# A change to a kernel

A Trainium2 kernel in raw Bass. Each change is traced through the code before it is run; then its result is given, and at the end why.

## The inputs

From the reference program:

~~~python
D_MODEL = 1024
BATCH = 1
SEQ = 512
DEPTH = 1
DEC_BATCH = 8
DEC_SEQ = 8
PAST_LEN = 1024
PAGE_SIZE = 128
MIX_WIDTH = D_MODEL
ATTN_WIDTH = MIX_WIDTH // 2
LRU_WIDTH = MIX_WIDTH - ATTN_WIDTH
N_HEADS = 4
V_DIM = ATTN_WIDTH // N_HEADS
QK_DIM = V_DIM // 2
N_LRU_BLOCKS = 8
LRU_BLOCK = LRU_WIDTH // N_LRU_BLOCKS
CONV_W = 4
LRU_C = 8.0
IN_WIDTH = 3 * ATTN_WIDTH + 2 * LRU_WIDTH
N_GROUPS = 4
EXPERTS_PER_GROUP = 8
N_EXPERTS = N_GROUPS * EXPERTS_PER_GROUP
TOP_K = 2
D_EXPERT = D_MODEL // 4
Q_BLOCK = 128
LN_EPS = 1e-5
DEEPNORM_ALPHA = (2 * DEPTH) ** 0.25
DEEPNORM_BETA = (8 * DEPTH) ** -0.25
kernel_name = 'hymba_diffattn_rglru_hmoe_step'
F32 = jnp.float32
~~~

The reference program's inputs, by name, type and shape:

~~~text
x_prompt: float32 [1, 512, 1024]
x_sample: float32 [8, 8, 1024]
cache_k: float32 [1, 80, 128, 4, 128]
cache_v: float32 [1, 80, 128, 4, 128]
state_h: float32 [1, 8, 512]
state_conv: float32 [1, 8, 3, 512]
page_table: int32 [8, 8]
w_in: float32 [1, 1024, 2560]
lambda_q1: float32 [1, 64]
lambda_k1: float32 [1, 64]
lambda_q2: float32 [1, 64]
lambda_k2: float32 [1, 64]
subln_g: float32 [1, 128]
conv_w: float32 [1, 4, 512]
conv_b: float32 [1, 512]
w_rg_a: float32 [1, 8, 64, 64]
b_rg_a: float32 [1, 8, 64]
w_rg_x: float32 [1, 8, 64, 64]
b_rg_x: float32 [1, 8, 64]
lru_lambda: float32 [1, 512]
w_out: float32 [1, 1024, 1024]
ln1_g: float32 [1, 1024]
ln1_b: float32 [1, 1024]
w_group_router: float32 [1, 1024, 4]
b_group_router: float32 [1, 4]
w_expert_router: float32 [1, 1024, 32]
b_expert_router: float32 [1, 32]
w_gate_e: float32 [1, 32, 1024, 256]
w_up_e: float32 [1, 32, 1024, 256]
w_down_e: float32 [1, 32, 256, 1024]
ln2_g: float32 [1, 1024]
ln2_b: float32 [1, 1024]
~~~

## The kernel

This version passes the check below. Parts that the changes do not touch are left out, as marked.

~~~python
from contextlib import ExitStack
import concourse.bass as bass
from concourse import mybir
F32, I32 = mybir.dt.float32, mybir.dt.int32
BF16, F16 = mybir.dt.bfloat16, mybir.dt.float16
ALU, ACT, AX = mybir.AluOpType, mybir.ActivationFunctionType, mybir.AxisListType
P = 128
D, SEQ, NB, SD, PAST, PAGE = 1024, 512, 8, 8, 1024, 128
NPG = PAST // PAGE
TS = NB * SD
T = SEQ + TS
NT = (T + P - 1) // P
KD = D // P
NH, W = 4, 512
IN_W = 5 * W
NBLK, BLK = 8, 64
HALF = T // 2
XSEG = SEQ + 3
SSEG = SD + 3
XLW = XSEG + NB * SSEG
NG, EPG, NE, FE = 4, 8, 32, 256
CAP = 64
RING = 3
FIRST_X = 3
PAIR0 = NE // 2
PAIRS = PAIR0 + 9
NPAIR = PAIRS + 1
ROUND0, ROUNDS = PAIR0 // RING, PAIRS // RING
TAB0 = 2 * RING * (ROUND0 - 1)
NEXTRA = 2 * PAIRS - NE
I_PAIRS, I_TAB = 0, 1
I_FULL = I_TAB + 2 * PAIRS - TAB0
I_REST, I_PREV = I_FULL + 1, I_FULL + RING
MOREQ = 8
SPARE = 2048
ALPHA, EPS, LRU_C = 2.0 ** 0.25, 1e-5, 8.0
LAM_INIT = 0.8 - 0.6
NEG = -1e30
GUW, DW = 2 * KD * FE, 2 * D
TILEW = GUW + DW
A_XT = 0
A_V = 0
A_XL = 4608
A_LRU = A_XL + 4 * XLW + 4
A_TMP = A_XL
A_KT, A_PE, A_PT, A_V1 = A_XL, A_XL + 4 * 1152, A_XL + 6 * 1152, A_XL + 7 * 1152
A_VN = 18560
A_BD = A_VN + NT * W
A_STG = A_BD + 2 * 4 * P
A_MSK = A_STG + 4 * W
A_WIN = 2 * 2 * TILEW
A_CAT = A_WIN + 2 * KD * W
A_KN = A_CAT + KD * T
A_QD = A_KN + NH * T
A_MOE = RING * 2 * TILEW
A_X1T = A_MOE
A_QZ = A_QD + NB * NH * 32
A_RT = A_X1T + KD * T
A_X = A_QZ + NH * 2 * SEQ
A_MORE = A_X - 4 * D
A_LN = A_X + NT * D
A_SM = A_LN + 2 * D
A_END = 53180
DVE_SUMS = 2
def build(nc, A, O):
    es = ExitStack()
    with es:
        def sem(name):
            return es.enter_context(nc.semaphore(name))
        arena = es.enter_context(nc.sbuf_tensor("arena", [P, A_END], F32))
        ps = es.enter_context(nc.psum_tensor("ps", [P, 8, 512], F32))
        x1_dram = nc.dram_tensor("x1_rows", (2 * T, D), F32, kind="Internal").ap()
        y_rows = nc.dram_tensor("y_rows", (2 * T, D), F32, kind="Internal").ap()
        def area(at, *dims):
            n = 1
            for d in dims:
                n *= d
            v = arena[:, at:at + n]
            if len(dims) == 2:
                v = v.rearrange("p (a b) -> p a b", b=dims[1])
            if len(dims) == 3:
                v = v.rearrange("p (a b c) -> p a b c", b=dims[1], c=dims[2])
            return v
        top = [A_SM]
        def small(*dims):
            n = 1
            for d in dims:
                n *= d
            at = top[0]
            top[0] += n
            assert top[0] <= A_END, top[0]
            return area(at, *dims)
        rtop = [A_RT]
        def rtemp(*dims):
            n = 1
            for d in dims:
                n *= d
            at = rtop[0]
            rtop[0] += n
            assert rtop[0] <= A_X, rtop[0]
            return area(at, *dims)
        xT = area(A_XT, KD, T)
        win = [area(A_WIN + i * KD * W, KD, W) for i in range(2)]
# ... lines 104 to 112 left out
        A_SPARE = A_X
        assert A_SPARE + TILEW <= A_LN + D
        lng, lnb = area(A_LN, D), area(A_LN + D, D)
        kstage = area(A_STG, 2, W)
        rows_in = area(A_STG + 2 * W, W)
# ... lines 118 to 130 left out
        def pages(*parts):
            return [area(at + g * W, W) for at, n in parts for g in range(n)]
        kpages = [pages((A_WIN + NPG * W, 8)), pages((A_QZ + NH * SEQ, 4), (A_V1 + NPG * W, 3), (A_BD + W, 1)), pages((A_WIN, 8))]
        vpages = [pages((A_V1, 8)), pages((A_V, 8)), pages((A_KN, 4), (A_VN, 4))]
# ... lines 135 to 138 left out
        pT = area(A_PT, 9, P)
        osm = [area(A_STG + i * P, P) for i in range(2)]
        oTs = area(A_STG + 2 * P, NB, 32)
        oTq = area(A_STG + 2 * W, NB, 32)
        oTr = area(A_STG + 3 * W, NB, 32)
        wout = area(A_WIN, KD, D)
        x1T = area(A_X1T, KD, T)
        xg = [area(A_MOE, D), area(A_MORE, D), area(A_MORE + D, D)]
        xTm = area(A_MOE + D, KD, P)
        sg = [area(A_MOE + 2 * D + i * P, P) for i in range(2)]
        hid = [area(A_MOE + 2 * D + (2 + i) * P, P) for i in range(2)]
        hT = [area(A_MOE + 2 * D + (4 + i) * P, P) for i in range(2)]
        ysb = [area(at, D) for at in (A_MOE + 2 * D + 6 * P, A_MORE + 2 * D, A_MORE + 3 * D)]
        assert A_MOE + 2 * D + 6 * P + 2 * W <= A_MORE
        yg = area(0, NT, 2, D)
        diag = area(A_MOE, 2 * NT, P)
        out2 = area(2 * NT * D, NT, D)
        sqr = area(3 * NT * D, 2, D)
        assert (3 * NT + 2) * D <= A_MOE
        ident = small(P)
        qcur = small(NH, 32)
        prm = small(4, 40)
        ends = small(4, 36)
        cl = small(4, 4)
        g08 = small(1)
        lex = small(4, 1)
        parti, partf = small(1).bitcast(I32), small(1)
        sc = small(32)
        mx, sm, rc = small(2, 2, NH), small(2, 2, NH), small(2, 2, NH)
        st = small(12)
        mv = small(NT, 2)
# ... lines 170 to 174 left out
        icur, jcur = small(RING).bitcast(I32), small(RING).bitcast(I32)
        wgt = small(2, NT)
        nhalf = small(NT)
        pw = small(NT)
        ssum, nmean, ssq, rstd2 = [small(NT) for _ in range(4)]
        eps2 = small(1)
        wr, rbias = rtemp(KD, NG + NE), rtemp(NG + NE)
        run, more, before, upto = rtemp(NE), rtemp(NE), rtemp(NE), rtemp(NE)
# ... lines 183 to 190 left out
        L = rtemp(NT, NG + NE)
# ... lines 192 to 202 left out
        at = A_X1T + 2 * NT * P
        assert A_MOE + D <= at
        pairoh = area(at, 2 * NT, NPAIR)
        cmp8 = area(at + 2 * NT * NPAIR, 2 * NT, NPAIR)
# ... lines 207 to 209 left out
        at = A_RT - NEXTRA * (NE + 1)
        assert at >= A_MOE + 2 * D + 6 * P + 2 * W
        xsel, xexp = area(at, NEXTRA, NE), area(at + NEXTRA * NE, NEXTRA)
        assert RING == 3 and I_PREV < 48 and 2 * T // (CAP + 1) <= NEXTRA
# ... lines 214 to 241 left out
        s_lgt = sem("logits_psum")
        s_ln2 = sem("ln2_params_in")
        s_re = sem("route_exp_in"); s_rx = sem("route_exp"); s_oh = sem("choice_onehots"); s_rk = sem("ranks_psum")
        s_ab = sem("slot_onehots"); s_tab = sem("slot_table_psum"); s_idx = sem("slot_table_ready"); s_xinfo = sem("further_experts"); s_info = sem("routing_done")
        s_wgu = [[sem(f"w_gate_up{i}_{u}") for u in range(2)] for i in range(RING)]
        s_wd = [[sem(f"w_down{i}_{u}") for u in range(2)] for i in range(RING)]
        s_wsp = sem("spare_slot_weights");
        s_gi = sem("gather_index"); s_gx = [sem(f"rows_gathered{i}") for i in range(RING)]; s_xt = sem("rows_transposed")
        s_xa = sem("xTm_half0"); s_xd = sem("xTm_half1")
        s_gu = [sem(f"gate_up{i}") for i in range(2)]; s_sg = [sem(f"silu{i}") for i in range(2)]
        s_h = [sem(f"hidden{i}") for i in range(2)]; s_ht = [sem(f"hidden_T{i}") for i in range(2)]
        s_hc = [sem(f"hT_ready{i}") for i in range(2)]; s_y = sem("down")
        s_yc = sem("y_copied"); s_yd = [sem(f"y_stored{i}") for i in range(RING)]
        s_yi = sem("store_index")
        s_diag = sem("weights_on_diagonals"); s_yw = sem("rows_weighed")
        s_yg = [sem(f"y_gathered{i}") for i in range(NT)]
        s_mv2 = sem("ln2_mean"); s_sq2 = sem("ln2_squares")
        s_turn = sem("pool_turns"); s_sturn = sem("sync_turns")
        s_fin = sem("result_ready"); s_res = sem("result_stored")
        def rows(t):
            return P if t < NT - 1 else TS
        XL, GL, Q, K_, V_ = 3, 4, 0, 1, 2
        ORDER = [XL, Q, K_, V_, GL]
        w_in = A["w_in"][0]
        STEPS = []
        for i in range(NT - 1):
            n = min(NH, W // ((i + 1) * P))
            STEPS += [(i, range(h, h + n)) for h in range(0, NH, n)]
        ends_tile = [max(n for n, (j, _) in enumerate(STEPS) if j == i) for i in range(NT - 1)]
        def tile_ended(n, after):
            return ends_tile.index(n - after) if n - after in ends_tile else None
        def moe_pairs(engine):
            return engine.value_load(info[0:1, I_PAIRS:I_PAIRS + 1], min_val=PAIR0, max_val=PAIRS)
        def full_rounds(engine, further=0):
            return engine.value_load(info[0:1, I_FULL:I_FULL + 1], min_val=ROUND0, max_val=(PAIRS - further) // RING)
        def moe_size(engine):
            return full_rounds(engine), [engine.value_load(info[0:1, I_REST + n:I_REST + n + 1], min_val=0, max_val=1) for n in range(RING - 1)]
        block = es.enter_context(nc.Block())
        @block.sync
        def _(sp):
            def load_x(t):
                if t < NT - 1:
                    sp.dma_start(x[:, t, :], A["x_prompt"][0, t * P:(t + 1) * P, :]).then_inc(s_x[t], 16)
                else:
                    sp.dma_start(x[0:TS, t, :], A["x_sample"].rearrange("b s d -> (b s) d")).then_inc(s_x[t], 16)
            def load_w(n, cols, done):
                src = w_in[:, ORDER[n] * W:(ORDER[n] + 1) * W].rearrange("(k p) n -> p k n", p=P)
                sp.dma_start(win[n % 2][:, :, cols], src[:, :, cols]).then_inc(done, 16)
# ... lines 290 to 303 left out
            def keys(b):
                at = [sp.value_load(ptab[0:1, bass.ds(b * NPG + g, 1)], min_val=0, max_val=n_phys - 1) for g in range(NPG)]
                if b == 0:
                    sp.wait_ge(s_pj, 25)
                elif b == 1:
                    sp.wait_ge(s_ends, 1)
                elif b == 2:
                    sp.wait_ge(s_pj, 33)
                else:
                    sp.wait_ge(s_ktp[1], 4 * (b - 2))
                for g in range(NPG):
                    sp.dma_start(kpages[b % 3][g], ck[bass.ds(at[g] * PAGE, PAGE), :]).then_inc(s_kin[b % 3], 16)
# ... lines 316 to 330 left out
            def load_gate_up(e, at, done):
                sp.dma_start(arena[:, at:at + GUW // 2], wg[bass.ds(e * D, D), :].rearrange("(p k) f -> p (k f)", p=P)).then_inc(done, 16)
                sp.dma_start(arena[:, at + GUW // 2:at + GUW], wu[bass.ds(e * D, D), :].rearrange("(p k) f -> p (k f)", p=P)).then_inc(done, 16)
            def load_down(e, at, done):
                sp.dma_start(area(at, 2, D), wd[bass.ds(e * FE, FE), :].rearrange("(a p) d -> p a d", p=P)).then_inc(done, 16)
# ... lines 336 to 350 left out
            def next_pair(prev, slot, expert, parts=(0, 1)):
                experts = [expert(u) for u in range(2)]
                for u in parts:
                    sp.wait_ge(s_gu[u], RING * prev + slot + 1)
                    sp.sem_inc(s_sturn, 1)
                    load_gate_up(experts[u], (2 * slot + u) * TILEW, s_wgu[slot][u])
                for u in parts:
                    sp.wait_ge(s_y, RING * prev + slot + 1)
                    sp.sem_inc(s_sturn, 1)
                    load_down(experts[u], (2 * slot + u) * TILEW + GUW, s_wd[slot][u])
# ... lines 361 to 371 left out
            def from_table(prev, slot):
                next_pair(prev, slot, lambda u: sp.value_load(
                    info[0:1, bass.ds(2 * RING * (prev - (ROUND0 - 2)) + 2 * slot + u + I_TAB, 1)], min_val=0, max_val=NE - 1))
# ... lines 375 to 380 left out
            for slot in range(RING - 1):
                with sp.If(rest[slot] > 0):
                    from_table(sp.value_load(info[0:1, I_PREV:I_PREV + 1], min_val=ROUND0 - 1, max_val=(PAIRS - slot - 1) // RING - 1), slot)
            sp.dma_start(x[:, 0:NT - 1, :], x1_dram[0:SEQ].rearrange("(t p) d -> p t d", p=P)).then_inc(s_ln2, 16)
            sp.dma_start(x[0:TS, NT - 1, :], x1_dram[SEQ:T]).then_inc(s_ln2, 16)
            sp.dma_start(lng, A["ln2_g"][0:1, :].to_broadcast([P, D])).then_inc(s_ln2, 16)
            sp.dma_start(lnb, A["ln2_b"][0:1, :].to_broadcast([P, D])).then_inc(s_ln2, 16)
            for slot in range(RING):
                sp.wait_ge(s_yd[slot], 16 * full + 16 * rest[slot] if slot < RING - 1 else 16 * full)
            sp.sem_inc(s_sturn, 1)
            for t in range(NT):
                r = rows(t)
                sp.dma_start(yg[0:r, t], y_rows.rearrange("(k n) d -> n k d", k=2)[t * P:t * P + r]).then_inc(s_yg[t], 16)
            for t in range(NT):
                sp.wait_ge(s_fin, t + 1)
                if t < NT - 1:
                    sp.dma_start(O["y_prompt"][0, t * P:(t + 1) * P, :], out2[:, t, :]).then_inc(s_res, 16)
                else:
                    sp.dma_start(O["y_sample"].rearrange("b s d -> (b s) d"), out2[0:TS, t, :]).then_inc(s_res, 16)
            sp.wait_ge(s_res, 16 * NT)
        @block.gpsimd
        def _(q):
            def pool_link(ins, state=[0]):
                state[0] += 1
                ins.then_inc(s_pch, 1)
                q.wait_ge(s_pch, state[0])
# ... lines 407 to 440 left out
            def values(b, ready):
                at = [q.value_load(ptab[0:1, bass.ds(b * NPG + g, 1)], min_val=0, max_val=n_phys - 1) for g in range(NPG)]
                ready()
                for g_ in range(NPG):
                    q.dma_start(vpages[b % 3][g_], cv[bass.ds(at[g_] * PAGE, PAGE), :]).then_inc(s_vin[b % 3], 16)
            for t in range(NT):
# ... lines 447 to 449 left out
                else:
                    dst = O["k_sample"][0].rearrange("b s h d -> (b s) (h d)")
                q.dma_start(dst, kstage[0:rows(t), t % 2, :]).then_inc(s_kout[t % 2], 16)
            q.wait_ge(s_pev[0], 26)
            q.wait_ge(s_pev[1], 24)
# ... lines 455 to 458 left out
            def row_scale(i):
                q.wait_ge(s_var, i + 1)
                g.tensor_tensor(ss, ss, nhalf[:, 0:NH], ALU.pow).then_inc(s_rs, 1)
# ... lines 462 to 470 left out
            def query(b):
                q.wait_ge(s_sc, b)
                q.wait_ge(s_cst, 3)
                g.tensor_copy(qcur, qd[:, b, :, :] if isinstance(b, int) else
                              arena[:, bass.ds(A_QD + b * (NH * 32), NH * 32)].rearrange("p (h c) -> p h c", h=NH)).then_inc(s_qc, 1)
# ... lines 476 to 483 left out
            def tails_free():
                q.wait_ge(s_pvp, len(STEPS))
                q.wait_ge(s_dc, 2)
                q.wait_ge(s_out, 16 * 6)
# ... lines 488 to 499 left out
            def gather(slot, j):
                if isinstance(j, int):
                    q.sem_inc(s_gi, 1)
                    rows_at = idx[:, j:j + 1]
                else:
                    g.tensor_copy(icur[:, slot:slot + 1], idx[:, bass.ds(j, 1)]).then_inc(s_gi, 1)
                    q.wait_ge(s_gi, j + 1)
                    rows_at = icur[:, slot:slot + 1]
                q.sem_inc(s_turn, 1)
                q.indirect_dma_start(out=xg[slot], out_offset=None, in_=x1_dram, in_offset=bass.IndirectOffsetOnAxis(ap=rows_at, axis=0),
                                     bounds_check=2 * T - 1, oob_is_err=False).then_inc(s_gx[slot], 16)
            def next_gather(prev, slot):
                q.wait_ge(s_xt, 2 * (RING * prev + slot) + 2)
                q.wait_ge(s_gx[slot], 16 * prev + 16)
                q.wait_ge(s_info, 1)
                gather(slot, RING * prev + RING + slot)
            def store(r, slot):
# ... lines 517 to 528 left out
                q.indirect_dma_start(out=y_rows, out_offset=bass.IndirectOffsetOnAxis(ap=rows_at, axis=0), in_=ysb[slot], in_offset=None,
                                     bounds_check=2 * T - 1, oob_is_err=False).then_inc(s_yd[slot], 16)
            gather(0, 0)
            q.wait_ge(s_info, 1)
# ... lines 533 to 536 left out
            def last_full(further):
                return q.value_load(info[0:1, I_PREV:I_PREV + 1], min_val=ROUND0 - 1, max_val=(PAIRS - further) // RING - 1)
# ... lines 539 to 554 left out
        def o_transpose(pe, i):
            pe.wait_ge(s_on, i + 1)
            if i:
                pe.wait_ge(s_oe, i)
            for h in range(NH):
                last = nc.tensor.transpose(ps[:, 7, h * P:(h + 1) * P], osb[i % 2][:, h, :], ident)
            last.then_inc(s_ot, 1)
        @block.tensor
        def _(pe):
            mm, tr = nc.tensor.matmul, nc.tensor.transpose
            pe.wait_ge(s_cst, 1)
            def x_transpose(t):
                pe.wait_ge(s_x[t], 16)
                for half in range(2):
                    if t:
                        pe.wait_ge(s_xe[half], t)
                    for kk in range(4):
                        k = 4 * half + kk
                        last = tr(ps[:, 4 + half, kk * P:kk * P + rows(t)], x[0:rows(t), t, k * P:(k + 1) * P], ident[0:rows(t), 0:rows(t)])
                    last.then_inc(s_xtp, 1)
# ... lines 575 to 577 left out
            def bank_free():
                n = unit[0]
                unit[0] += 1
                if n >= 2:
                    pe.wait_ge(s_pev[n % 2], 2 * (n // 2))
                return 2 * (n % 2)
            def k_rows(t):
                if t >= 2:
                    pe.wait_ge(s_kc, t - 1)
                for h in range(NH):
                    last = tr(ps[0:rows(t), 4 + t % 2, h * P:(h + 1) * P], kTn[:, h, t * P:t * P + rows(t)], ident)
                last.then_inc(s_kt, 1)
# ... lines 590 to 647 left out
            def gate_half(c):
                m, h = c // 2, c % 2
                if c == 0:
                    pe.wait_ge(s_win[0], 80)
                else:
                    pe.wait_ge(s_pev[1], 24 + c)
                for k in range(KD):
                    last = mm(ps[:, 5, 0:HALF], win[0][:, k, m * P:(m + 1) * P], xT[:, k, h * HALF:(h + 1) * HALF], start=k == 0, stop=k == KD - 1)
                last.then_inc(s_pj, 1)
            def ends_rows():
                pe.wait_ge(s_pev[1], 32)
                pe.wait_ge(s_ends, 1)
                for t in range(4):
                    last = tr(ps[0:36, 5, t * P:(t + 1) * P], ends[:, t, :], ident)
                last.then_inc(s_endp, 1)
            def scores(n):
                i, heads = STEPS[n]
                w = (i + 1) * P
                if n >= 2:
                    pe.wait_ge(s_exp, n - 1)
                for j, h in enumerate(heads):
                    for m in range(2):
                        half = slice(64 * m, 64 * m + 64)
                        last = mm(ps[:, 2 * (n % 2) + m, j * w:(j + 1) * w], qs[half, h, i * P:(i + 1) * P], kTn[half, h, 0:w], start=True, stop=True)
                last.then_inc(s_sp, 1)
            def transposes(n):
                i, heads = STEPS[n]
                pe.wait_ge(s_w, n + 1)
                if n:
                    pe.wait_ge(s_wc, n)
                for kt in range(len(heads) * (i + 1)):
                    last = tr(ps[:, 4, kt * P:(kt + 1) * P], wdiff[n % 2][:, kt * P:(kt + 1) * P], ident)
                last.then_inc(s_wt, 1)
            def values(n):
                i, heads = STEPS[n]
                pe.wait_ge(s_wc, n + 1)
                if heads[0] == 0 and i:
                    pe.wait_ge(s_oc, i)
                for j, h in enumerate(heads):
                    for kt in range(i + 1):
                        at = j * (i + 1) + kt
                        last = mm(ps[:, 6, h * P:(h + 1) * P], wT[n % 2][:, at * P:(at + 1) * P], vn[:, kt, h * P:(h + 1) * P],
                                  start=kt == 0, stop=kt == i)
                last.then_inc(s_pvp, 1)
# ... lines 692 to 709 left out
            pe.wait_ge(s_wc, len(STEPS))
            def keys_transpose(b, u, g, first=False):
                if g == 0:
                    pe.wait_ge(s_kin[b % 3], 16 * NPG * (b // 3 + 1))
                if not (first and g < 2):
                    pe.wait_ge(s_ktc[g % 2], 4 * b + g // 2)
                for h in range(NH):
                    last = tr(ps[:, 3 + g % 2, h * P:(h + 1) * P], kpages[b % 3][g][:, h * P:(h + 1) * P], ident)
                last.then_inc(s_ktp[g % 2], 1)
            def sample_scores(b):
                pe.wait_ge(s_qc, b + 1)
                pe.wait_ge(s_ktc[0], 4 * b + 4)
                pe.wait_ge(s_ktc[1], 4 * b + 4)
                pe.wait_ge(s_exs, b)
                pe.wait_ge(s_cst, 3)
                for c in range(3):
                    for h in range(NH):
                        last = mm(ps[32 * h:32 * h + 32, c, 0:384], qcur[:, h, :], kT[:, h, c * 384:(c + 1) * 384], start=True, stop=True)
                last.then_inc(s_sc, 1)
            def probs_transpose(b, u, grp):
                k0, k1 = ((0, 4), (4, 8), (8, 9))[grp]
                if grp == 0:
                    pe.wait_ge(s_exs, b + 1)
                if grp == 2:
                    pe.wait_ge(s_pta, 2 * b + 1)
                for kt in range(k0, k1):
                    last = tr(ps[:, 5 + grp % 2, (kt - k0) * P:(kt - k0 + 1) * P], pes[u][:, kt, :], ident)
                last.then_inc(s_ptp, 1)
# ... lines 738 to 750 left out
            def combine(b, u):
                pe.wait_ge(s_os, b + 1)
                if not (isinstance(b, int) and b == 0):
                    pe.wait_ge(s_oct, b)
                mm(ps[:, 7, 256:288], osm[u], sel, start=True, stop=True).then_inc(s_cmb, 1)
            def sample(b, u, first=False, last=False):
                if not last:
                    keys_transpose(b + 1, 1 - u, 0)
# ... lines 759 to 783 left out
            def first_tile(half):
                ks = range(KD // 2 * half, KD // 2 * (half + 1))
                pe.wait_ge(s_wo[half], 16)
                for h in range(2):
                    for k in ks:
                        last = mm(ps[:, 3 + h, :], cat[:, k, 0:P], wout[:, k, h * W:(h + 1) * W], start=k == 0, stop=k == KD - 1)
                return last
# ... lines 791 to 799 left out
            def squares():
                pe.wait_ge(s_lc, 5)
                pe.wait_ge(s_sq, 1)
                mm(ps[:, 6, 0:NB * 32], ones, oTq.rearrange("p b c -> p (b c)"), start=True, stop=True).then_inc(s_sqm, 1)
            def x1_transpose(t):
                pe.wait_ge(s_x1, t + 1)
                for half in range(2):
                    if t:
                        pe.wait_ge(s_x1e[half], t)
                    for kk in range(4):
                        k = 4 * half + kk
                        last = tr(ps[:, 4 + half, kk * P:kk * P + rows(t)], x[0:rows(t), t, k * P:(k + 1) * P], ident[0:rows(t), 0:rows(t)])
                    last.then_inc(s_x1t, 1)
            def logits(t):
                if t == 0:
                    pe.wait_ge(s_rt, 64)
                for h in range(2):
                    pe.wait_ge(s_x1e[h], t + 1)
                for k in range(KD):
                    last = mm(ps[0:rows(t), 6, t * 36:t * 36 + 36], x1T[:, k, t * P:t * P + rows(t)], wr[:, k, :], start=k == 0, stop=k == KD - 1)
                last.then_inc(s_lgt, 1)
# ... lines 821 to 848 left out
            def keep_running(n):
                for _ in range(n):
                    mm(ps[:, 7, :], ident, lnb[:, 0:W], start=True, stop=True)
# ... lines 852 to 870 left out
            def rows_transpose(r, slot):
                pe.wait_ge(s_gx[slot], 16 * r + 16)
                for half in range(2):
                    for kk in range(4):
                        k = 4 * half + kk
                        last = tr(ps[:, 2 + half, kk * P:(kk + 1) * P], xg[slot].rearrange("p (c k) -> p k c", k=KD)[:, k, :], ident)
                    last.then_inc(s_xt, 1)
            rows_transpose(0, 0)
            def pair(r, slot):
                j = RING * r + slot
                pe.wait_ge(s_xa, j + 1)
                pe.wait_ge(s_xd, j + 1)
                spare = isinstance(j, int) and j == RING
                at = [A_SPARE if spare and u == 0 else (2 * slot + u) * TILEW for u in range(2)]
                for u in range(2):
                    if spare and u == 0:
                        pe.wait_ge(s_wsp, 48)
                    else:
                        pe.wait_ge(s_wgu[slot][u], 32 * r + 32)
                    gu = area(at[u], 2, KD, FE)
                    pe.wait_ge(s_info, 1)
                    for k in range(KD):
                        for fh in range(2):
                            last = mm(ps[fh * 64:fh * 64 + 64, u, 0:256], xTm[:, k, u * CAP:(u + 1) * CAP], gu[:, :, k, fh * P:(fh + 1) * P],
                                      start=k == 0, stop=k == KD - 1)
                    last.then_inc(s_gu[u], 1)
                def hidden_transpose(u):
                    pe.wait_ge(s_h[u], j + 1)
                    tr(ps[:, (4, 7)[u], 0:P], hid[u], ident).then_inc(s_ht[u], 1)
                hidden_transpose(0)
                rows_transpose(r if slot < RING - 1 else r + 1, (slot + 1) % RING)
                hidden_transpose(1)
                for u in range(2):
                    pe.wait_ge(s_hc[u], j + 1)
                    if not (spare and u == 0):
                        pe.wait_ge(s_wd[slot][u], 16 * r + 16)
                dn = [area(at[u] + GUW, 2, D) for u in range(2)]
                if not (isinstance(j, int) and j == 0):
                    pe.wait_ge(s_yc, j)
                pe.wait_ge(s_info, 1)
                for fh in range(2):
                    for dh in range(2):
                        for u in range(2):
                            last = mm(ps[u * 64:u * 64 + 64, 5 + dh, :], hT[u][:, fh * CAP:(fh + 1) * CAP], dn[u][:, fh, dh * W:(dh + 1) * W],
                                      start=fh == 0, stop=fh == 1)
                last.then_inc(s_y, 1)
            for r in range(2):
                for slot in range(RING):
                    pair(r, slot)
            full, rest = moe_size(pe)
            with pe.Fori(2, full) as r:
                for slot in range(RING):
                    pair(r, slot)
            for slot in range(RING - 1):
                with pe.If(rest[slot] > 0):
                    pair(full_rounds(pe, slot + 1), slot)
            pe.wait_ge(s_diag, 1)
            for _ in range(10):
                mm(ps[:, 7, :], ident, diag[:, 0:4, :].rearrange("p a b -> p (a b)"), start=True, stop=True)
            for t in range(DVE_SUMS, NT):
                r = rows(t)
                pe.wait_ge(s_yg[t], 16)
                if t >= DVE_SUMS + 2:
                    pe.wait_ge(s_mv2, t - 1)
                for h in range(2):
                    for k in range(2):
                        last = mm(ps[0:r, 2 * (t % 2) + h, :], diag[0:r, k * NT + t, 0:r], yg[0:r, t, k, h * W:(h + 1) * W], start=k == 0, stop=k == 1)
                last.then_inc(s_yw, 1)
        @block.scalar
        def _(act):
            a = nc.scalar
            def x_half(t, half, dst, src_sem, count, done):
                act.wait_ge(src_sem, count)
                a.copy(dst[:, 4 * half:4 * half + 4, t * P:t * P + rows(t)],
                       ps[:, 4 + half, :].rearrange("p (k c) -> p k c", k=4)[:, :, 0:rows(t)]).then_inc(done, 1)
            for t in range(NT):
                x_half(t, 1, xT, s_xtp, 2 * t + 2, s_xe[1])
            act.wait_ge(s_win[1], 16)
            act.dma_start(ptab[0:1, 0:NB * NPG], A["page_table"].rearrange("b n -> (b n)").unsqueeze(0)).then_inc(s_pt, 16)
            for n, name in enumerate(("lambda_q1", "lambda_k1", "lambda_q2", "lambda_k2")):
                act.dma_start(lamv[:, n, :], A[name][0:1, :].to_broadcast([P, BLK])).then_inc(s_ln1, 16)
            act.dma_start(g08, A["subln_g"][0].unsqueeze(1)).then_inc(s_ln1, 16)
            act.dma_start(lng, A["ln1_g"][0:1, :].to_broadcast([P, D])).then_inc(s_ln1, 16)
            act.dma_start(lnb, A["ln1_b"][0:1, :].to_broadcast([P, D])).then_inc(s_ln1, 16)
            act.wait_ge(s_le, 1)
# ... lines 956 to 966 left out
            for m in range(8):
# ... lines 968 to 970 left out
                for h in range(2):
                    a.activation(dst[:, m // 2, h * HALF:(h + 1) * HALF], ps[:, b + h, 0:HALF], ACT.Sigmoid,
                                 bias=prm[:, m // 2, 5 + m % 2:6 + m % 2]).then_inc(s_pev[(unit + m) % 2], 1)
            act.wait_ge(s_lam, 1)
            for n in range(2):
                act.wait_ge(s_pev[n], 16)
            for t in range(4):
                a.activation(th[:, t, :], rg[:, t, :], ACT.Tanh, scale=cl[:, t, 0:1]).then_inc(s_th, 1)
                act.wait_ge(s_th, 2 * t + 1)
                a.activation(rg[:, t, :], rg[:, t, :], ACT.Exp, scale=cl[:, t, 0:1]).then_inc(s_th, 1)
            unit = 16
            for m in range(4):
# ... lines 983 to 986 left out
                if m == 1:
                    act.wait_ge(s_m2, 1)
                    a.activation(th, th, ACT.Sqrt).then_inc(s_mult, 1)
            unit = 20
            for t in range(NT):
# ... lines 992 to 1000 left out
                if t >= 2:
                    act.wait_ge(s_kout[t % 2], 16 * (t // 2))
                a.copy(kstage[0:rows(t), t % 2, :], ps[0:rows(t), 4 + t % 2, :]).then_inc(s_kc, 1)
            act.wait_ge(s_dc, 1)
            a.activation(sc[:, 4:6], sc[:, 0:2], ACT.Exp).then_inc(s_lex, 1)
            def gate_half_out(c):
                if c == 0:
                    act.wait_ge(s_ends, 1)
                act.wait_ge(s_pj, 26 + c)
                a.copy(glr[:, c // 2, c % 2 * HALF:(c % 2 + 1) * HALF], ps[:, 5, 0:HALF]).then_inc(s_pev[1], 1)
            def ends_rows_out():
                act.wait_ge(s_endp, 1)
                a.copy(ends_out[0:36, :], ps[0:36, 5, :]).then_inc(s_endc, 1)
            def gelu():
                act.wait_ge(s_pev[1], 32)
                a.activation(glr, glr, ACT.Gelu_apprx_tanh).then_inc(s_gelu, 1)
            def exps(n):
                i, heads = STEPS[n]
                w = (i + 1) * P
                act.wait_ge(s_mxp, n + 1)
                if n >= 2:
                    act.wait_ge(s_w, n - 1)
                for m in range(2):
                    for j in range(len(heads)):
                        last = a.activation(pexp[n % 2][:, m, j * w:(j + 1) * w], ps[:, 2 * (n % 2) + m, j * w:(j + 1) * w], ACT.Exp,
                                            bias=mx[:, n % 2, m, j:j + 1], accum_out=sm[:, n % 2, m, j:j + 1])
                last.then_inc(s_exp, 1)
            def o_out(i):
                act.wait_ge(s_ot, i + 1)
                a.activation(cat[:, 0:NH, i * P:(i + 1) * P], ps[:, 7, :].rearrange("p (h c) -> p h c", h=NH), ACT.Copy,
                             scale=g08[:, 0:1]).then_inc(s_oe, 1)
            def weights_out(n):
                i, heads = STEPS[n]
                w = len(heads) * (i + 1) * P
                act.wait_ge(s_wt, n + 1)
                if n >= 2:
                    act.wait_ge(s_pvp, n - 1)
                a.copy(wT[n % 2][:, 0:w], ps[:, 4, 0:w]).then_inc(s_wc, 1)
# ... lines 1039 to 1062 left out
            def probs(b, grp):
                act.wait_ge(s_ptp, 3 * b + grp + 1)
                act.wait_ge(s_cst, 3)
                act.wait_ge(s_pvs, b)
                k0, k1 = ((0, 4), None, (8, 9))[grp]
                a.copy(pT[:, k0:k1, :], ps[:, 5, 0:(k1 - k0) * P].rearrange("p (k c) -> p k c", c=P)).then_inc(s_pta, 1)
            def keys_out(b, g):
                act.wait_ge(s_ktp[0], 4 * b + g // 2 + 1)
                act.wait_ge(s_sc, b)
                a.copy(kT[:, :, g * P:(g + 1) * P], ps[:, 3, :].rearrange("p (h c) -> p h c", h=NH)).then_inc(s_ktc[0], 1)
            def sample(b, u, last=False):
                if not last:
                    keys_out(b + 1, 0)
                act.wait_ge(s_mxs, b + 1)
                a.activation(pes[u].rearrange("p (c k) j -> p c (k j)", c=3), ps[:, 0:3, 0:384], ACT.Exp,
                             bias=coef[:, u:u + 1], accum_out=coef[:, 2 + u:3 + u]).then_inc(s_exs, 1)
                if last:
                    gelu()
# ... lines 1081 to 1091 left out
            for b in range(1, NB - 1):
                sample(b, b % 2)
            sample(NB - 1, 1, last=True)
            act.wait_ge(s_sq, 2)
            a.activation(oTr, oTr, ACT.Sqrt).then_inc(s_srs, 1)
            def x1_half(t):
                x_half(t, 1, x1T, s_x1t, 2 * t + 2, s_x1e[1])
# ... lines 1099 to 1110 left out
            def x_rows(j):
                act.wait_ge(s_xt, 2 * j + 1)
                act.wait_ge(s_info, 1)
                a.copy(xTm[:, 0:4, :].rearrange("p k c -> p (k c)"), ps[:, 2, :]).then_inc(s_xa, 1)
            x_rows(0)
            def pair(r, slot):
                j = RING * r + slot
                for u in range(2):
                    act.wait_ge(s_gu[u], j + 1)
                    a.activation(sg[u], ps[:, u, 0:P], ACT.Silu).then_inc(s_sg[u], 1)
                x_rows(j + 1)
                act.wait_ge(s_y, j + 1)
                if not isinstance(r, int):
                    act.wait_ge(s_yd[slot], 16 * r)
                act.wait_ge(s_info, 1)
                a.copy(ysb[slot], ps[:, 5:7, :].rearrange("p a b -> p (a b)")).then_inc(s_yc, 1)
            for slot in range(RING):
                pair(0, slot)
            with act.Fori(1, full) as r:
                for slot in range(RING):
                    pair(r, slot)
            for slot in range(RING - 1):
                with act.If(rest[slot] > 0):
                    pair(full_rounds(act, slot + 1), slot)
            for t in range(NT):
                r = rows(t)
                act.wait_ge(s_mv2, t + 1)
                a.activation(sqr[0:r, t % 2, :], x[0:r, t, :], ACT.Square, bias=nmean[0:r, t:t + 1], accum_out=ssq[0:r, t:t + 1]).then_inc(s_sq2, 1)
                act.wait_ge(s_sq2, 2 * t + 1)
                a.activation(rstd2[0:r, t:t + 1], ssq[0:r, t:t + 1], ACT.Sqrt, scale=1.0 / D, bias=eps2[0:r, :]).then_inc(s_sq2, 1)
        @block.vector
        def _(dve):
            v = nc.vector
            cnt = [0]
            def link(ins):
                cnt[0] += 1
                ins.then_inc(s_ch, 1)
                dve.wait_ge(s_ch, cnt[0])
            def x_half(t, dst, src_sem, count, done):
                dve.wait_ge(src_sem, count)
                v.tensor_copy(dst[:, 0:4, t * P:t * P + rows(t)],
                              ps[:, 4, :].rearrange("p (k c) -> p k c", k=4)[:, :, 0:rows(t)]).then_inc(done, 1)
            for t in range(NT):
                x_half(t, xT, s_xtp, 2 * t + 1, s_xe[0])
            dve.wait_ge(s_rows, 1)
# ... lines 1156 to 1246 left out
            def maxima(n):
                i, heads = STEPS[n]
                w = len(heads) * (i + 1) * P
                dve.wait_ge(s_sp, n + 1)
                sps = ps[:, 2 * (n % 2):2 * (n % 2) + 2, 0:w].rearrange("p m (h c) -> p m h c", h=len(heads))
                diagonal = sps[:, :, :, i * P:]
                link(v.tensor_tensor(diagonal, diagonal, dmask.unsqueeze(1).unsqueeze(1).broadcast_to([P, 2, len(heads), P]), ALU.add))
                link(v.tensor_reduce(mx[:, n % 2, :, 0:len(heads)], sps, AX.X, ALU.max, negate=True))
                dve.sem_inc(s_mxp, 1)
# ... lines 1256 to 1271 left out
            def squares(i):
                dve.wait_ge(s_oc, i + 1)
                link(v.tensor_tensor(osq, osb[i % 2], osb[i % 2], ALU.mult))
                link(v.tensor_reduce(ss, osq, AX.X, ALU.add))
                v.tensor_scalar(ss, ss, 1.0 / P, EPS, ALU.mult, ALU.add).then_inc(s_var, 1)
            def norm(i):
                dve.wait_ge(s_rs, i + 1)
                v.tensor_tensor(osb[i % 2], osb[i % 2], ss.unsqueeze(2).broadcast_to([P, NH, P]), ALU.mult).then_inc(s_on, 1)
# ... lines 1280 to 1298 left out
            PER = 2
            def chain(b, ins):
                step[0] += 1
                ins.then_inc(s_sch, 1)
                dve.wait_ge(s_sch, PER * b + (step[0] - 1) % PER + 1)
            def keys_out(b, g):
                dve.wait_ge(s_ktp[1], 4 * b + g // 2 + 1)
                dve.wait_ge(s_sc, b)
                v.tensor_copy(kT[:, :, g * P:(g + 1) * P], ps[:, 4, :].rearrange("p (h c) -> p h c", h=NH)).then_inc(s_ktc[1], 1)
            def combined_out(b):
                dve.wait_ge(s_cmb, b + 1)
                dve.wait_ge(s_cst, 3)
                v.tensor_copy(oTs[:, b, :], ps[:, 7, 256:288]).then_inc(s_oct, 1)
            def normalised(b, u):
                dve.wait_ge(s_pvs, b + 1)
                dve.wait_ge(s_cst, 3)
                v.tensor_scalar(osm[u], ps[:, 7, 0:P], sc[:, 10 + u:11 + u], None, ALU.mult).then_inc(s_os, 1)
            def sample(b, u, first=False, last=False):
                dve.wait_ge(s_sc, b + 1)
                dve.wait_ge(s_cst, 3)
# ... lines 1319 to 1321 left out
                dve.wait_ge(s_cst, 3)
                v.tensor_reduce(coef[:, u:u + 1], ps[:, 0:3, 0:384], AX.XY, ALU.max, negate=True).then_inc(s_mxs, 1)
                if not last:
                    keys_out(b + 1, 1)
# ... lines 1326 to 1375 left out
            def stats(t, done):
                r = rows(t)
                v.bn_stats(st[0:r, 0:6], x[0:r, t, 0:512])
                link(v.bn_stats(st[0:r, 6:12], x[0:r, t, 512:D]))
                link(v.bn_aggr(mv[0:r, t, :], st[0:r, :]))
                v.tensor_scalar(pw[0:r, t:t + 1], mv[0:r, t, 1:2], EPS, None, ALU.add).then_inc(done, 1)
            def tile(t):
                r = rows(t)
# ... lines 1384 to 1418 left out
            def over(ap, m):
                return ap.unsqueeze(2).broadcast_to([P, ap.shape[1], m])
            def under(ap, n):
                return ap.unsqueeze(1).broadcast_to([P, n, ap.shape[1]])
            def first_max(src, n, out_max, onehot, tmp, first):
                link(v.tensor_reduce(out_max, src, AX.X, ALU.max))
                link(v.tensor_tensor(tmp, src, over(out_max, n), ALU.is_equal))
                link(v.tensor_scalar(tmp, tmp, -1000.0, None, ALU.mult))
                link(v.tensor_tensor(tmp, tmp, under(io128f[:, 0:n], NT), ALU.add))
                link(v.tensor_reduce(first, tmp, AX.X, ALU.min))
                link(v.tensor_tensor(onehot, tmp, over(first, n), ALU.is_equal))
# ... lines 1430 to 1474 left out
            link(v.tensor_tensor(m1, m1, m2, ALU.mult))
            link(v.reciprocal(wgt[:, 0, :], m1))
            link(v.tensor_tensor(wgt[:, 1, :], wgt[:, 0, :], rexp[:, :, NG], ALU.mult))
            size = cmp8.rearrange("p a b -> p (a b)")
            evens, third = size[:, 0:PAIRS - PAIR0], size[:, 16:20]
# ... lines 1480 to 1495 left out
            def x_rows(j):
                dve.wait_ge(s_xt, 2 * j + 2)
                dve.wait_ge(s_info, 1)
                v.tensor_copy(xTm[:, 4:8, :].rearrange("p k c -> p (k c)"), ps[:, 3, :]).then_inc(s_xd, 1)
# ... lines 1500 to 1502 left out
            link(v.tensor_scalar(xexp, xexp, float(NE - 1), None, ALU.min))
            link(v.tensor_copy(info[:, I_TAB + NE - TAB0:I_FULL], xexp))
            dve.sem_inc(s_xinfo, 1)
            with dve.Fori(0, pairs) as j:
                for u in range(2):
                    dve.wait_ge(s_sg[u], j + 1)
                    v.tensor_tensor(hid[u], ps[:, u, P:2 * P], sg[u], ALU.mult).then_inc(s_h[u], 1)
                dve.wait_ge(s_ht[0], j + 1)
                v.tensor_copy(hT[0], ps[:, 4, 0:P]).then_inc(s_hc[0], 1)
                x_rows(j + 1)
                dve.wait_ge(s_ht[1], j + 1)
                v.tensor_copy(hT[1], ps[:, 7, 0:P]).then_inc(s_hc[1], 1)
            dve.wait_ge(s_y, pairs)
            dve.wait_ge(s_xa, pairs + 1)
            for n in range(2 * NT):
                last = v.tensor_scalar(diag[:, n, :], ident, wgt[:, n // NT, n % NT:n % NT + 1], None, ALU.mult)
            last.then_inc(s_diag, 1)
            dve.wait_ge(s_ln2, 64)
            link(v.tensor_scalar(x[:, 0:DVE_SUMS, :], x[:, 0:DVE_SUMS, :], ALPHA, None, ALU.mult))
            link(v.memset(eps2, EPS))
            def centre(t):
                r = rows(t)
                last = v.tensor_scalar(nmean[0:r, t:t + 1], ssum[0:r, t:t + 1], -1.0 / D, None, ALU.mult)
                last.then_inc(s_mv2, 1)
            def gain(t):
                r = rows(t)
                dve.wait_ge(s_mv2, t + 1)
                link(v.scalar_tensor_tensor(out=out2[0:r, t, :], in0=x[0:r, t, :], scalar=nmean[0:r, t:t + 1], in1=lng[0:r, :], op0=ALU.add, op1=ALU.mult))
            def close(t):
                r = rows(t)
                dve.wait_ge(s_sq2, 2 * t + 2)
                link(v.reciprocal(rstd2[0:r, t:t + 1], rstd2[0:r, t:t + 1]))
                v.scalar_tensor_tensor(out=out2[0:r, t, :], in0=out2[0:r, t, :], scalar=rstd2[0:r, t:t + 1], in1=lnb[0:r, :],
                                       op0=ALU.mult, op1=ALU.add).then_inc(s_fin, 1)
            for t in range(NT):
                r = rows(t)
                if t < DVE_SUMS:
                    dve.wait_ge(s_yg[t], 16)
                    for k in range(2):
                        link(v.scalar_tensor_tensor(out=x[:, t, :], in0=yg[:, t, k, :], scalar=wgt[:, k, t:t + 1], in1=x[:, t, :],
                                                    op0=ALU.mult, op1=ALU.add, accum_out=ssum[:, t:t + 1] if k else None))
                else:
                    dve.wait_ge(s_yw, t - DVE_SUMS + 1)
                    link(v.scalar_tensor_tensor(out=x[0:r, t, :], in0=x[0:r, t, :], scalar=ALPHA,
                                                in1=ps[0:r, 2 * (t % 2):2 * (t % 2) + 2, :].rearrange("p a b -> p (a b)"),
                                                op0=ALU.mult, op1=ALU.add, accum_out=ssum[0:r, t:t + 1]))
                centre(t)
                if t:
                    close(t - 1)
                gain(t)
            close(NT - 1)
_INS = ['x_prompt', 'x_sample', 'cache_k', 'cache_v', 'state_h', 'state_conv', 'page_table',
        'w_in', 'lambda_q1', 'lambda_k1', 'lambda_q2', 'lambda_k2', 'subln_g',
        'conv_w', 'conv_b', 'w_rg_a', 'b_rg_a', 'w_rg_x', 'b_rg_x', 'lru_lambda', 'w_out',
        'ln1_g', 'ln1_b', 'w_group_router', 'b_group_router', 'w_expert_router', 'b_expert_router',
        'w_gate_e', 'w_up_e', 'w_down_e', 'ln2_g', 'ln2_b']
_OUTS = [('y_prompt', (1, SEQ, D)), ('y_sample', (NB, SD, D)),
         ('k_prompt', (1, 1, SEQ, NH, P)), ('v_prompt', (1, 1, SEQ, NH, P)),
         ('h_prompt', (1, 1, W)), ('conv_prompt', (1, 1, 3, W)),
         ('k_sample', (1, NB, SD, NH, P)), ('v_sample', (1, NB, SD, NH, P)),
         ('h_sample', (1, NB, W)), ('conv_sample', (1, NB, 3, W))]
def kernel(**inputs):
    import numpy as _np
    import concourse.bacc as _bacc
    from concourse import mybir as _mybir
    from concourse.bass_utils import run_bass_kernel_spmd as _run
    nc = _bacc.Bacc("TRN2", target_bir_lowering=False, num_devices=1)
    arrays, ins, outs = {}, {}, {}
    for name in _INS:
        a = _np.ascontiguousarray(inputs[name])
        arrays[f"in_{name}_dram"] = a
        ins[name] = nc.dram_tensor(f"in_{name}_dram", a.shape, _mybir.dt.from_np(a.dtype), kind="ExternalInput").ap()
    for name, shape in _OUTS:
        outs[name] = nc.dram_tensor(f"out_{name}_dram", shape, _mybir.dt.float32, kind="ExternalOutput").ap()
    build(nc, ins, outs)
    r = _run(nc, [arrays], core_ids=[0])
    return tuple(r.results[0][f"out_{name}_dram"] for name, _ in _OUTS)
~~~

## The check

Each version is built for the chip and then run in the instruction-level simulator with its race detector on. The run must end, and the outputs must be finite and agree with the reference within bounds. A version can fail by a data race, a semaphore race, a deadlock, NaN or inf, wrong values, a read of memory that it has not written, or a refusal by the build. The simulator fills memory that was never written with NaN and refuses most reads of bytes that still belong to an earlier tile.

## Change 1, to the kernel above

~~~diff
--- before.py
+++ after.py
@@ -61,7 +61,6 @@
 A_LN = A_X + NT * D
 A_SM = A_LN + 2 * D
 A_END = 53180
-DVE_SUMS = 2
 def build(nc, A, O):
     es = ExitStack()
     with es:
@@ -151,7 +150,7 @@
         ysb = [area(at, D) for at in (A_MOE + 2 * D + 6 * P, A_MORE + 2 * D, A_MORE + 3 * D)]
         assert A_MOE + 2 * D + 6 * P + 2 * W <= A_MORE
         yg = area(0, NT, 2, D)
-        diag = area(A_MOE, 2 * NT, P)
+        diag, adiag = area(A_MOE, 2 * NT, P), area(A_MOE + 2 * NT * P, P)
         out2 = area(2 * NT * D, NT, D)
         sqr = area(3 * NT * D, 2, D)
         assert (3 * NT + 2) * D <= A_MOE
@@ -255,7 +254,7 @@
         s_yi = sem("store_index")
         s_diag = sem("weights_on_diagonals"); s_yw = sem("rows_weighed")
         s_yg = [sem(f"y_gathered{i}") for i in range(NT)]
-        s_mv2 = sem("ln2_mean"); s_sq2 = sem("ln2_squares")
+        s_mv2 = sem("ln2_mean"); s_sq2 = sem("ln2_squares"); s_sum = sem("row_sums")
         s_turn = sem("pool_turns"); s_sturn = sem("sync_turns")
         s_fin = sem("result_ready"); s_res = sem("result_stored")
         def rows(t):
@@ -925,16 +924,23 @@
                 with pe.If(rest[slot] > 0):
                     pair(full_rounds(pe, slot + 1), slot)
             pe.wait_ge(s_diag, 1)
-            for _ in range(10):
-                mm(ps[:, 7, :], ident, diag[:, 0:4, :].rearrange("p a b -> p (a b)"), start=True, stop=True)
-            for t in range(DVE_SUMS, NT):
+            pe.wait_ge(s_ln2, 64)
+            def residual(t):
                 r = rows(t)
+                for h in range(2):
+                    mm(ps[0:r, 2 * (t % 4) + h, :], adiag[0:r, 0:r], x[0:r, t, h * W:(h + 1) * W], start=True, stop=False)
+            for t in range(NT - 1):
+                residual(t)
+            for t in range(NT):
+                r = rows(t)
+                if t == NT - 1:
+                    pe.wait_ge(s_fin, 1)
+                    pe.wait_ge(s_sq2, 3)
+                    residual(t)
                 pe.wait_ge(s_yg[t], 16)
-                if t >= DVE_SUMS + 2:
-                    pe.wait_ge(s_mv2, t - 1)
                 for h in range(2):
                     for k in range(2):
-                        last = mm(ps[0:r, 2 * (t % 2) + h, :], diag[0:r, k * NT + t, 0:r], yg[0:r, t, k, h * W:(h + 1) * W], start=k == 0, stop=k == 1)
+                        last = mm(ps[0:r, 2 * (t % 4) + h, :], diag[0:r, k * NT + t, 0:r], yg[0:r, t, k, h * W:(h + 1) * W], start=False, stop=k == 1)
                 last.then_inc(s_yw, 1)
         @block.scalar
         def _(act):
@@ -1132,12 +1138,21 @@
             for slot in range(RING - 1):
                 with act.If(rest[slot] > 0):
                     pair(full_rounds(act, slot + 1), slot)
-            for t in range(NT):
+            def total(t):
+                return ps[0:rows(t), 2 * (t % 4):2 * (t % 4) + 2, :].rearrange("p a b -> p (a b)")
+            def sums(t):
+                r = rows(t)
+                act.wait_ge(s_yw, t + 1)
+                a.activation(sqr[0:r, 0, :], total(t), ACT.Copy, accum_out=ssum[0:r, t:t + 1]).then_inc(s_sum, 1)
+            def spread(t):
                 r = rows(t)
                 act.wait_ge(s_mv2, t + 1)
-                a.activation(sqr[0:r, t % 2, :], x[0:r, t, :], ACT.Square, bias=nmean[0:r, t:t + 1], accum_out=ssq[0:r, t:t + 1]).then_inc(s_sq2, 1)
-                act.wait_ge(s_sq2, 2 * t + 1)
-                a.activation(rstd2[0:r, t:t + 1], ssq[0:r, t:t + 1], ACT.Sqrt, scale=1.0 / D, bias=eps2[0:r, :]).then_inc(s_sq2, 1)
+                a.activation(sqr[0:r, 1, :], total(t), ACT.Square, bias=nmean[0:r, t:t + 1], accum_out=ssq[0:r, t:t + 1]).then_inc(s_sq2, 1)
+                act.wait_ge(s_sq2, 3 * t + 1)
+                a.activation(rstd2[0:r, t:t + 1], ssq[0:r, t:t + 1], ACT.Sqrt, scale=1.0 / D, bias=eps2[0:r, :]).then_inc(s_sq2, 2)
+            for t in range(NT):
+                sums(t)
+                spread(t)
         @block.vector
         def _(dve):
             v = nc.vector
@@ -1515,42 +1530,29 @@
             dve.wait_ge(s_y, pairs)
             dve.wait_ge(s_xa, pairs + 1)
             for n in range(2 * NT):
-                last = v.tensor_scalar(diag[:, n, :], ident, wgt[:, n // NT, n % NT:n % NT + 1], None, ALU.mult)
-            last.then_inc(s_diag, 1)
+                v.tensor_scalar(diag[:, n, :], ident, wgt[:, n // NT, n % NT:n % NT + 1], None, ALU.mult)
+            v.tensor_scalar(adiag, ident, ALPHA, None, ALU.mult).then_inc(s_diag, 1)
+            link(v.memset(eps2, EPS))
             dve.wait_ge(s_ln2, 64)
-            link(v.tensor_scalar(x[:, 0:DVE_SUMS, :], x[:, 0:DVE_SUMS, :], ALPHA, None, ALU.mult))
-            link(v.memset(eps2, EPS))
             def centre(t):
                 r = rows(t)
-                last = v.tensor_scalar(nmean[0:r, t:t + 1], ssum[0:r, t:t + 1], -1.0 / D, None, ALU.mult)
-                last.then_inc(s_mv2, 1)
+                dve.wait_ge(s_sum, t + 1)
+                v.tensor_scalar(nmean[0:r, t:t + 1], ssum[0:r, t:t + 1], -1.0 / D, None, ALU.mult).then_inc(s_mv2, 1)
             def gain(t):
                 r = rows(t)
                 dve.wait_ge(s_mv2, t + 1)
-                link(v.scalar_tensor_tensor(out=out2[0:r, t, :], in0=x[0:r, t, :], scalar=nmean[0:r, t:t + 1], in1=lng[0:r, :], op0=ALU.add, op1=ALU.mult))
+                link(v.scalar_tensor_tensor(out=out2[0:r, t, :], in0=ps[0:r, 2 * (t % 4):2 * (t % 4) + 2, :].rearrange("p a b -> p (a b)"),
+                                            scalar=nmean[0:r, t:t + 1], in1=lng[0:r, :], op0=ALU.add, op1=ALU.mult))
             def close(t):
                 r = rows(t)
-                dve.wait_ge(s_sq2, 2 * t + 2)
+                dve.wait_ge(s_sq2, 3 * t + 3)
                 link(v.reciprocal(rstd2[0:r, t:t + 1], rstd2[0:r, t:t + 1]))
                 v.scalar_tensor_tensor(out=out2[0:r, t, :], in0=out2[0:r, t, :], scalar=rstd2[0:r, t:t + 1], in1=lnb[0:r, :],
                                        op0=ALU.mult, op1=ALU.add).then_inc(s_fin, 1)
             for t in range(NT):
-                r = rows(t)
-                if t < DVE_SUMS:
-                    dve.wait_ge(s_yg[t], 16)
-                    for k in range(2):
-                        link(v.scalar_tensor_tensor(out=x[:, t, :], in0=yg[:, t, k, :], scalar=wgt[:, k, t:t + 1], in1=x[:, t, :],
-                                                    op0=ALU.mult, op1=ALU.add, accum_out=ssum[:, t:t + 1] if k else None))
-                else:
-                    dve.wait_ge(s_yw, t - DVE_SUMS + 1)
-                    link(v.scalar_tensor_tensor(out=x[0:r, t, :], in0=x[0:r, t, :], scalar=ALPHA,
-                                                in1=ps[0:r, 2 * (t % 2):2 * (t % 2) + 2, :].rearrange("p a b -> p (a b)"),
-                                                op0=ALU.mult, op1=ALU.add, accum_out=ssum[0:r, t:t + 1]))
                 centre(t)
-                if t:
-                    close(t - 1)
                 gain(t)
-            close(NT - 1)
+                close(t)
 _INS = ['x_prompt', 'x_sample', 'cache_k', 'cache_v', 'state_h', 'state_conv', 'page_table',
         'w_in', 'lambda_q1', 'lambda_k1', 'lambda_q2', 'lambda_k2', 'subln_g',
         'conv_w', 'conv_b', 'w_rg_a', 'b_rg_a', 'w_rg_x', 'b_rg_x', 'lru_lambda', 'w_out',
~~~

### Trace

1. Hunks in order.
 - `DVE_SUMS` goes.
 - `adiag` is added at `A_MOE + 2*NT*P`, P columns.
 - `s_sum` is added.
 - PE tail: ten filler matmuls into bank 7 and `pe.wait_ge(s_mv2, t - 1)` go. `pe.wait_ge(s_ln2, 64)` and `residual(t)` come in, the bank becomes `2 * (t % 4) + h`, all NT tiles are summed on PE, and waits on `s_fin` and `s_sq2` precede tile 4.
 - ACT tail: `sums` and `spread` read PSUM and write `sqr`, `ssum`, `ssq`, `rstd2`. `s_sq2` rises by 3 per tile.
 - DVE tail: it writes `adiag`, `centre` waits on `s_sum`, `gain` reads PSUM, and `close(t)` follows `gain(t)`. The scaling of x and the sums into x go.

2. Sizes. T = 576, NT = 5, TS = 64. Relative to A_MOE, `diag` is 0..1280 and `adiag` is 1280..1408. `xTm` is 1024..2048, so `adiag` is its block k = 2, in the half ACT writes. Is that block free? DVE holds `dve.wait_ge(s_y, pairs)`, so PE has read `xTm` for the last pair, and `dve.wait_ge(s_xa, pairs + 1)`, so ACT's extra `x_rows(pairs)` has landed. DVE's own half is 1536..2048, outside `adiag`. `hid` and `ysb[0]` start at 2048 and above. The placement is sound.

3. Is `adiag` written before PE reads it? Its instruction carries `.then_inc(s_diag, 1)`, last after the ten diag writes on strict-FIFO DVE. PE waits `s_diag` >= 1. The source x arrives by two of the four DMAs that make `s_ln2` 64. That wait covers the x load of all tiles, and nothing writes x afterwards now.

4. Accumulation flags. For t = 0, `residual(0)` writes banks 0 and 1 with start=True, then two matmuls each with start=False and stop on k = 1. The same holds for tile 1 in banks 2, 3; tile 2 in 4, 5; tile 3 in 6, 7. One group per bank is open, so no group clears another's bits. Tile 4 has r = 64 rows in banks 0, 1, with start=True again. The result is alpha*x + w0*y0 + w1*y1, as before.

5. Reuse of banks 0, 1 by tile 4. `s_sq2` receives 1 from Square and 2 from Sqrt: after tile 0 it is 3. `pe.wait_ge(s_sq2, 3)` needs both, so ACT's reads of tile 0 are over. `s_fin` >= 1 follows `close(0)`, after the linked `gain(0)`. Middle trip t = 2: Sqrt waits for 7, close waits for 9. Last t = 4: 13 and 15. No other increment can meet those values.

6. Could the new cycle hang? PE's matmuls for tiles 0..3 precede the wait on `s_fin`. ACT `sums(0)` needs `s_yw` 1, DVE `centre(0)` needs `s_sum` 1, `spread(0)` needs `s_mv2` 1, `close(0)` needs `s_sq2` 3. All are reachable from PE's earlier work. The five `s_yw` increments match the waits up to 5.

7. Operands. `gain` has one PSUM tensor input, lng from SBUF and a [P,1] scalar, which is within the one-PSUM-input rule. ACT reads PSUM and writes SBUF fp32. `eps2` is linked before `centre`, so it is complete before `s_mv2` lets `spread` go on.

8. Who used banks 0..7 last before the residuals? Banks 0, 1 are read by the Silu and by the `hid` product, both before the last `s_y`. Bank 2 is ACT's `x_rows(pairs)`, covered by `s_xa`. Banks 3, 4 and 7 are DVE copies ahead of the diag writes in DVE order. Banks 5 and 6 hold the down product. ACT's `pair` ends with `act.wait_ge(s_y, j + 1)` and `a.copy(ysb[slot], ps[:, 5:7, :]...).then_inc(s_yc, 1)`.

9. Does any wait put that last copy before `residual(2)`, h = 1 (bank 5), and `residual(3)`, h = 0 (bank 6)? The old tail touched only banks 0..3 and 7, so it needed none. PE's last wait on `s_yc` is `pe.wait_ge(s_yc, j)` with j = pairs - 1, which covers the copies of earlier pairs. `s_diag` descends from `s_y` = pairs and `s_xa` = pairs + 1. In ACT's order `x_rows(j + 1)` stands before the `ysb` copy, so neither value implies the copy.

10. Could `s_ln2` supply the order? SP issues those four DMAs after the `from_table` branches, whose printed waits are on `s_gu` and `s_y` of the previous round. The `s_yd` waits, which do descend from `s_yc`, come only after the ln2 DMAs. PE waits on `s_yg[0]`, which would carry that order, only after all four residuals have been issued. Lines 375 to 380 are left out, but they precede the remainder pairs. The copy of 1024 columns from banks 5, 6 and PE's start=True writes there are therefore unordered: a read against a write on the same bytes.

11. A second place: `spread(t)` and `gain(t)` both start on `s_mv2` >= t + 1. For t = 0, ACT Square reads banks 0, 1 while DVE reads the same banks and partitions. Nothing orders the two; `close` waits on `s_sq2` only after `gain`. The Trainium skill's page "PSUM — Partial Sum Buffer" says two engines on one bank and quadrant at once is an error, reads against reads included. Previously ACT read x from SBUF, so this overlap is new and arises for all five tiles.

12. Weighing. Arithmetic, semaphore counts and placement hold. Two orderings are missing: the last down-product copy against the residuals in banks 5 and 6, and ACT against DVE on each tile's banks. The first is met earliest and is a true read/write conflict, even if the eleven diagonal writes and the load leave the copy time to finish. The second overlaps on nearly any schedule. Both belong to the same class, so a race report is the forecast.

Verdict before the run: it fails with a data race (chance of passing: 7 in 100).

### Result

The version failed with a data race.

~~~text
PsumBankConflict: PSUM bank conflict (core 0): PE WRITE(ps) and the earlier Activation READ(ps) both use PSUM bank 5, partitions 0-31, and nothing orders them: the earlier instruction is Activation instruction #274 and engine PE is only synchronized with Activation instructions through #273.
Prior Instruction I-6682 : ACT TensorCopy wait:S[routing_done]>=1 out=[dt.float32@arena_set+42752:[[53180, 128], [1, 1024]]] in=[dt.float32@ps_set+2560:[[4096, 128], [1, 1024]]]  update:S[y_copied]++1
Current Instruction I-6010 :  PE Matmult out=[dt.float32@ps_set+2560:[[4096, 128], [1, 512]]] in=[dt.float32@arena_set+47360:[[53180, 128], [1, 512]], dt.float32@arena_set+38144:[[53180, 128], [1, 128]]] start_tensor_calc=True stop_tensor_calc=False tile_size=(128, 128) tile_position=(0, 0) 
~~~

## Trying a fix

Step 9 found it: `s_yc` is `y_copied`, the copy from `ps_set+2560` is bank 5, and Matmult I-6010 is `residual(2)`, h = 1. DVE must await all copies before `s_diag`. Step 11's unordered `Square` and `gain` reads need an edge too.

~~~diff
--- before.py
+++ after.py
@@ -1530,4 +1530,5 @@
             dve.wait_ge(s_y, pairs)
             dve.wait_ge(s_xa, pairs + 1)
+            dve.wait_ge(s_yc, pairs)
             for n in range(2 * NT):
                 v.tensor_scalar(diag[:, n, :], ident, wgt[:, n // NT, n % NT:n % NT + 1], None, ALU.mult)
@@ -1542,4 +1543,5 @@
                 r = rows(t)
                 dve.wait_ge(s_mv2, t + 1)
+                dve.wait_ge(s_sq2, 3 * t + 1)
                 link(v.scalar_tensor_tensor(out=out2[0:r, t, :], in0=ps[0:r, 2 * (t % 4):2 * (t % 4) + 2, :].rearrange("p a b -> p (a b)"),
                                             scalar=nmean[0:r, t:t + 1], in1=lng[0:r, :], op0=ALU.add, op1=ALU.mult))
~~~

ACT raises `s_yc` once per pair, so `pairs` is reachable and `s_diag` then orders every `ysb` copy before the residuals. `s_sq2` reaches 3t + 1 at `Square`, which needs only `centre(t)`, so `gain(t)` cannot deadlock; the later rise by 2 is ordered after that count. Remaining risks are a hidden conflict in left-out lines or the `Copy` with `accum_out`. Both seem small. Chance of passing: 88 in 100.

The patched version passed the check.

The run confirms that the patched program meets the check; neither edit was run alone, so the `gain` edge is not proven necessary by a run, and the patched version was not run on a chip. The patch supplies both missing orderings. "DVE must await all copies" is too strong: a PE wait for all copies would also do. It gives up overlap of the last `ysb` copy with the diagonal writes, `residual(0)`, `residual(1)` and the bank 4 half of `residual(2)`, and of `Square` with `gain`.

## Why change 1 failed

The deciding rule, from the message and the Trainium skill's page "PSUM — Partial Sum Buffer", is that two engines on one bank and quadrant need an order. Before the change the tail left banks 5 and 6 alone, and ACT and DVE took x from SBUF. The same rule covers the reads of `Square` and `gain`. On a chip an overlap brings error 1004 and wrong data; the start=True write could also destroy uncopied sums. Whether the two meet in time was not run.

The trace in hindsight. The forecast of a data race was right. Steps 8 to 10 decided it and hold. Step 10 named left-out lines without resting on them. The first result settles the doubt over bank 5; bank 6 has the same missing order, but the message does not name it. Step 11's second fault was not reached by the first run. The patched version orders it, with `gain` waiting for `s_sq2` at 3t + 1, so its pass does not show what the check would have said of that fault.

To carry over. When a tail phase starts writing PSUM banks that an earlier phase still drains, check for each such bank that the writer's waits reach the last drain itself, directly or through another engine, and not merely the matmul before it or another copy earlier in the draining engine's order. When two engines are moved to read one PSUM bank and quadrant, give their reads an order too.
